# A change to a kernel

A Trainium2 kernel in raw Bass. Each change is traced through the code before it is run; then its result is given, and at the end why.

## The inputs

From the reference program:

~~~python
D_MODEL = 1024
BATCH = 1
SEQ = 256
DEPTH = 2
CHUNK = 64
N_MIXERS = 2
ROPE_THETA = 500000.0
EPS = 1e-6
A_HEADS = 16
A_KV_HEADS = 4
A_HEAD_DIM = 64
A_ROT = A_HEAD_DIM // 4
IDX_HEADS = 8
IDX_DIM = 64
IDX_ROT = IDX_DIM // 4
IDX_TOPK_MAX = 256
IDX_WEIGHT_SCALE = (IDX_HEADS ** -0.5) * (IDX_DIM ** -0.5)
A_QBLK = CHUNK
A_IN = A_HEADS * A_HEAD_DIM + 2 * A_KV_HEADS * A_HEAD_DIM + IDX_HEADS * IDX_DIM + IDX_DIM + IDX_HEADS
B_HEADS = 16
B_NOPE = 64
B_ROPE = 32
B_V = 64
B_Q_LORA = 384
B_KV_LORA = 256
B_QBLK = 128
B_IN = B_Q_LORA + B_KV_LORA + B_ROPE
D_FF = 4 * D_MODEL
N_A = (DEPTH + 1) // 2
N_B = DEPTH // 2
N_META = 16
POOL_WINDOWS = (2, 4, 8, 16)
N_POOL_GROUPS = len(POOL_WINDOWS)
POOL_GROUP = D_MODEL // N_POOL_GROUPS
DIFF_HEAD_DIM = 64
DIFF_HEADS = D_MODEL // (2 * DIFF_HEAD_DIM)
D_FF_2 = 256 * ((8 * D_MODEL // 3 + 255) // 256)
Q_BLOCK = 128
N_POOL_LAYERS = (DEPTH + 1) // 2
N_ATTN_LAYERS = DEPTH // 2
_drawn_inputs = setup_inputs
def setup_inputs(seed=0):
    out = dict(first_inputs(seed))
    for name, value in second_inputs(seed + 1).items():
        if name != "x":
            out[name + "_2"] = value
    return out
def setup_inputs(seed=0):
    import zlib
    import numpy as np
    out = dict(_drawn_inputs(seed))
    spreads = {}
    factors = {'b_q_norm': 8.0,
     'b_kv_norm': 8.0,
     'ffn_norm_post_2': 3.556,
     'mix_norm_post_2': 2.851,
     'attn_lambda_q1_2': 5.519,
     'attn_lambda_k1_2': 5.336,
     'attn_lambda_q2_2': 7.352,
     'attn_subln_2': 5.179}
    for name, (base, spread) in spreads.items():
        noise = np.random.default_rng([zlib.crc32(name.encode()), seed]).standard_normal(out[name].shape)
        drawn = base * np.exp(spread * noise) if base else spread * noise
        out[name] = __import__('jax').numpy.asarray(drawn.astype(out[name].dtype))
    for name, factor in factors.items():
        out[name] = (out[name] * factor).astype(out[name].dtype)
    return out
~~~

## The kernel

This version passes the check below. Parts that the changes do not touch are left out, as marked.

~~~python
from contextlib import ExitStack
import math
import numpy as np
import concourse.bass as bass
from concourse import mybir
F32 = mybir.dt.float32
F32R = mybir.dt.float32r
I32 = mybir.dt.int32
ACT = mybir.ActivationFunctionType
ALU = mybir.AluOpType
AX = mybir.AxisListType
ds = bass.ds
P = 128
D = 1024
KD = D // P
SEQ = 256
META = 16
T2 = SEQ + META
CHUNK = 64
TOPK = 64
EPS = 1e-6
THETA = 500000.0
A_HEADS, A_KV, HD = 16, 4, 64
A_ROT = HD // 4
IDX_HEADS = 8
IDX_SCALE = (IDX_HEADS ** -0.5) * (HD ** -0.5)
A_SCALE = HD ** -0.5
Q_COLS, KV_COLS, QI_COLS = A_HEADS * HD, A_KV * HD, IDX_HEADS * HD
B_HEADS, B_NOPE, B_ROPE, B_V = 16, 64, 32, 64
B_QK = B_NOPE + B_ROPE
# ... lines 31 to 33 left out
D_FF = 4 * D
KF = D_FF // P
D_FF2 = 256 * ((8 * D // 3 + 255) // 256)
KF2 = D_FF2 // P
WINDOWS = (2, 4, 8, 16)
DIFF_HEADS = 8
# ... lines 40 to 42 left out
NEG = -1e30
TAKEN = -3e38
SINGLES = [(k, k + 1) for k in range(KD)]
PAIRS = [(k, k + 2) for k in range(0, KD, 2)]
C_ID = 0
C_INVA = C_ID + P
C_INVB = C_INVA + 1
C_RA = C_INVB + 1
C_RB = C_RA + P
C_CHUNK = C_RB + B_QK
C_CAUSAL = C_CHUNK + 2 * SEQ
C_ALL = C_CAUSAL + 2 * T2
# ... lines 55 to 58 left out
GAIN = {}
# ... lines 60 to 104 left out
class Counts:
    def __init__(self):
        self.n = {}
    def add(self, name, k=1):
        self.n[name] = self.n.get(name, 0) + k
        return self.n[name]
    def get(self, name):
        return self.n.get(name, 0)
class Gemm:
    def __init__(self, name, sizes, units, reader="dve_evac", dmas=None):
        self.name, self.sizes, self.units, self.reader = name, sizes, units, reader
        self.dmas = dmas or [1] * len(sizes)
def plan():
    def mlp(i):
        return [Gemm(f"mlp_up{i}", [KD * 256] * (KF // 2), KF // 2), Gemm(f"mlp_down{i}", [16 * P] * (KD * 2), KD)]
# ... lines 120 to 126 stand in the diff
        Gemm("b_out", [KD * 256] * 4, 4), *mlp(1),
        *ffn(0), Gemm("pool", [8 * 256], 4, "act_evac"), *ffn(1),
# ... lines 129 to 134 left out
        g.c0, g.u0, g.r0 = chunk, unit, read[g.reader]
        g.before = dict(read)
# ... lines 137 to 143 left out
def two_blocks_kernel(nc, A, consts, window, out):
    G, SIZES, LANDED = plan()
    N_CHUNKS = len(SIZES)
    ctx = ExitStack()
    with ctx:
        def sb(name, shape, dt=F32):
            return ctx.enter_context(nc.sbuf_tensor(name, shape, dt))
        def sem(name):
            return ctx.enter_context(nc.semaphore(name))
        cursor = [(nc.sbuf_base + 63) // 64 * 64]
        def place(name, shape, dt=F32, offset=None):
            size = 4 * int(np.prod(shape[1:]))
            if offset is None:
                offset = cursor[0]
                cursor[0] += (size + 31) // 32 * 32
                assert cursor[0] <= nc.sbuf_usable_end, name
            return nc.alloc_sbuf_tensor_at(name, shape, dt, offset=offset)
# ... lines 161 to 164 left out
        XH = place("xg_high", [P, KD, T2], F32R)
        XL = place("xg_low", [P, KD, T2], F32R)
        F = place("mixer_out", [P, KD, T2])
        cst = place("constants", [P, C_ALL])
        winv = place("window_inverse", [P, len(WINDOWS), T2])
        ones = place("ones", [P, P])
        eps = place("epsilon", [P, 1])
        gain = place("gains", [P, N_VEC_A + N_VEC_B])
        squares = place("squares", [P, KD, T2])
        sq = [squares[:, 2 * i:2 * i + 2] for i in range(2)]
        sqsum = place("square_sum", [P, T2])
# ... lines 176 to 178 left out
        rstd = place("rstd", [P, T2])
        ta = [place(f"evac_a{i}", [P, 2, T2]) for i in range(2)]
        tb = [place(f"evac_b{i}", [P, 2, T2]) for i in range(2)]
        cosA, sinA, cosB, sinB = (place(n, [P, SEQ]) for n in ("cos_a", "sin_a", "cos_b", "sin_b"))
        lam = place("lambda_cols", [P, 8])
        rowsum = place("row_sums", [P, 4, 2])
# ... lines 185 to 190 stand in the diff
        region_end = cursor[0]
        sub = [region]
        def alias(name, shape, dt=F32):
            t = place(name, shape, dt, offset=sub[0])
            sub[0] += 4 * int(np.prod(shape[1:]))
            assert sub[0] <= region_end, name
            return t
        Sm = [alias(f"scores{i}", [P, 2, T2]) for i in range(2)]
# ... lines 199 to 202 left out
        qA = alias("a_q", [P, 8, SEQ])
        kA = alias("a_k", [P, 2, SEQ])
# ... lines 205 to 211 stand in the diff
        top8 = alias("a_top8", [P, 8])
        sub[0] = per_layer
# ... lines 214 to 241 left out
        vF = F
        ident = cst[:, C_ID:C_ID + P]
        rotA, rotB = cst[:, C_RA:C_RA + P], cst[0:B_QK, C_RB:C_RB + B_QK]
        acc = [ctx.enter_context(nc.psum_tensor(f"acc{i}", [P, 2, 512], F32)) for i in range(2)]
        sp = [ctx.enter_context(nc.psum_tensor(f"spare{i}", [P, 2, 512], F32)) for i in range(2)]
        normps = sp[1][:, 1]
        rstd2 = place("rstd_second", [P, T2])
        names = """x_in meta_in vec_in const_in window_in pos_in lambda_in w_landed0 w_landed1 w_high w_low w_used
# ... lines 250 to 256 stand in the diff
        block = ctx.enter_context(nc.Block())
        @block.sync
        def _(sp_):
            def load_chunk(c, src, it=None, per=0, parts=None):
                if c >= 2 or it is not None:
                    sp_.wait_ge(S["w_low"], at(c - 1, it, per))
# ... lines 263 to 267 left out
                else:
                    k = src.shape[1]
                    wide = sum(n for _, n in parts)
# ... lines 271 to 292 left out
            def ffn(n):
                up, down = G[f"ffn_up{n}"], G[f"ffn_down{n}"]
# ... lines 295 to 304 left out
            w = rows(A["a_w_in"][0])
            c, qi0 = G["a_in"].c0, Q_COLS + 2 * KV_COLS
# ... lines 307 to 318 stand in the diff
            for j, (a, b) in enumerate(((0, 256), (256, 512), (512, 672))):
                load_chunk(G["b_in"].c0 + j, w[:, :, a:b])
            straight("q_up", A["b_w_q_up"][0], 4 * B_QK)
            for j in range(4):
                c = G["kv_up"].c0 + j
                sp_.wait_ge(S["w_low"], c - 1)
# ... lines 325 to 348 left out
        def _(pool):
# ... lines 350 to 356 left out
        def _(pe):
            n = Counts()
            def begin(g, but=0):
                for name, value in g.before.items():
                    if value:
                        pe.wait_ge(S[name], value - (but if name == "dve_evac" else 0))
            def wait_unit(g, j, it=None, per=0):
                if j >= 2:
                    pe.wait_ge(S[g.reader], at(g.r0 + j - 1, it, per))
            def three(dst, high_w, low_w, high, low, first, last):
                pe.matmul(dst, high_w, high, start=first, stop=False)
                pe.matmul(dst, high_w, low, start=False, stop=False)
# ... lines 369 to 386 stand in the diff
                            w, rows_ = tiles(c, k, m)
                        ins = three(acc[u % 2][0:rows_, m, 0:T], *w, XH[:, k, T0:T0 + T], XL[:, k, T0:T0 + T],
                                    k == 0, k == KD - 1)
                ins.then_inc(S["w_used"], 1)
            def xg_waits(groups):
                waits = [None] * KD
                for a, b in groups:
                    waits[a] = (S["xg_ready"], n.add("xg_ready"))
                return waits
# ... lines 396 to 399 left out
            def turn_rope(g, j, rows_, tiles, rot):
                u = g.u0 + j
                pe.wait_ge(S["dve_evac"], g.r0 + j + 1)
                pe.matmul(sp[0][0:rows_, u % 2, 0:tiles * SEQ], rot, ta[u % 2][0:rows_, 0:tiles, 0:SEQ],
                          start=True, stop=True).then_inc(S["rope_turned"], 1)
            def down(g, T, K, chunks):
                kc = K // chunks
                def unit(j, it=None):
# ... lines 408 to 410 left out
                    for q in range(chunks):
# ... lines 412 to 419 left out
                        ins.then_inc(S["w_used"], 1)
                begin(g, but=1)
                pe.wait_ge(S["hid_ready"], n.get("hid_ready") - 1)
                unit(0)
                begin(g)
                unit(1)
# ... lines 426 to 433 stand in the diff
                with pe.Fori(0, g.units // 2 - 1) as i:
                    for j in range(2, 4):
# ... lines 436 to 446 stand in the diff
                done = n.get("v_ready")
                q = 0
                for t0, nt in token_tiles:
                    for first in range(0, tiles, 4):
                        if q >= 4:
                            pe.wait_ge(S["v_ready"], done + q - 3)
                        for m in range(first, min(first + 4, tiles)):
                            ins = pe.transpose(sp[(q // 2) % 2][0:nt, q % 2, (m - first) * P:(m - first + 1) * P],
                                               src[:, m, t0:t0 + nt], ident)
# ... lines 456 to 466 stand in the diff
                def turn_probs(p):
                    pe.wait_ge(S[probs_by], n.add(probs_by))
# ... lines 469 to 474 left out
                def make_out(p):
# ... lines 476 to 478 left out
                    tiles = prob_tiles(pieces[p][0])
# ... lines 480 to 519 left out
            for k in range(KD):
                ins = pe.transpose(sp[0][:, 0, k * META:(k + 1) * META], meta_rows[:, k * P:(k + 1) * P],
                                   ident[0:META, 0:META])
            ins.then_inc(S["vec_turned"], 1)
# ... lines 524 to 574 stand in the diff
            mlp(0)
            g = G["b_in"]
            begin(g)
            wide(g, 0, META, SEQ, xg_waits(SINGLES))
            sum_squares(SEQ, KD)
            wide(g, 1, META, SEQ)
            def latent_and_key(c, k, m):
# ... lines 582 to 588 stand in the diff
                for t, (dst, weights) in enumerate(tiles(u)):
# ... lines 590 to 592 left out
                ins.then_inc(S["w_used" if last else "part_full"], 1)
# ... lines 594 to 616 left out
            for j in range(8):
# ... lines 618 to 620 left out
                def keys(u, c=c):
# ... lines 622 to 629 left out
            pe.wait_ge(S["q_ready"], n.add("q_ready"))
# ... lines 631 to 633 left out
            attention([(i, m) for m in range(8) for i in range(2)],
                      lambda i, m: [(qB[0:B_QK, 2 * m + c, i * P:(i + 1) * P],
                                     kB[0:B_QK, 2 * m + c, 0:(i + 1) * P]) for c in range(2)],
                      halves,
# ... lines 638 to 652 stand in the diff
                pe.wait_ge(S["xg_ready"], n.add("xg_ready"))
                wait_unit(g, j)
                for m in range(2):
                    for k in range(2):
                        a = (2 * j + k) * 256 + m * P
# ... lines 658 to 668 stand in the diff
            before = 2 * len(pieces)
            def turn_values(q):
                i, half = q // 2, q % 2
                nt = META if i == 2 else P
                pe.wait_ge(S["dve_evac"], g.r0 + 4)
                if q >= 4:
                    pe.wait_ge(S["v_ready"], n.get("v_ready") + q - 3)
# ... lines 676 to 679 left out
            def make_scores(p):
                i, h = pieces[p]
                nk, d0 = (i + 1) * P + META, i * P + META
# ... lines 683 to 713 left out
            pe.wait_ge(S["dve_evac"], g.r0 + 9)
# ... lines 715 to 718 left out
            N = len(pieces)
            for p in range(N + 2):
# ... lines 721 to 729 stand in the diff
                    if i == 0:
                        pe.wait_ge(S["exp_done"], before + N)
                    for k in range(4):
# ... lines 733 to 743 stand in the diff
                    for k in range(4):
                        ins = pe.transpose(acc[i][:, halfk, k * P:(k + 1) * P],
                                           X[:, 4 * halfk + k, META + i * P:META + (i + 1) * P], ident)
                    ins.then_inc(S["y_turned"], 1)
        def unit_full(g, j):
            if g.name in ("q_up", "kv_up", "pool"):
                per_chunk = g.units // len(g.sizes)
                if j % per_chunk < per_chunk - 1:
                    done = {"q_up": 0, "kv_up": 4, "pool": 8}[g.name]
                    return S["part_full"], done + j // per_chunk * (per_chunk - 1) + j % per_chunk + 1
                return S["w_used"], g.c0 + j // per_chunk + 1
            chunks = len(g.sizes) // g.units
            return S["w_used"], g.c0 + (j + 1) * chunks
        @block.scalar
        def _(act):
            n = Counts()
            def link(ins):
                ins.then_inc(S["act_step"], 1)
                act.wait_ge(S["act_step"], n.add("act_step"))
            def split(c, it=None, per=0):
                if c >= N_CHUNKS:
                    return
                act.wait_ge(S[f"w_landed{c % 2}"], at(LANDED[c], it, 8 * per))
                if c >= 2:
                    act.wait_ge(S["w_used"], at(c - 1, it, per))
                act.activation(whi[c % 2][:, 0:SIZES[c]], raw[c % 2][:, 0:SIZES[c]], ACT.Copy).then_inc(S["w_high"], 1)
# ... lines 770 to 774 left out
            def make_squares(a, b, T0, T, width, src):
                act.activation(squares[:, a:b, 0:T], src[:, a:b, T0:T0 + T], ACT.Square,
                               scale=width ** -0.5).then_inc(S["sq_made"], 1)
# ... lines 778 to 790 left out
            def residual(g, gcol, then):
                for j in range(4):
                    if j < 3:
                        split(g.c0 + j + 2)
                    act.wait_ge(S["dve_evac"], g.r0 + j + 1)
                    make_squares(2 * j, 2 * j + 2, META, SEQ, D, X)
                n.add("squares")
                act.wait_ge(S["w_used"], g.c0 + 4)
# ... lines 799 to 808 stand in the diff
                def unit(j, it=None):
# ... lines 810 to 813 left out
                    act.wait_ge(S["dve_evac"], at(g.r0 + j + 1, it, 2))
                    act.activation(tb[par][:, :, 0:SEQ], ta[par][:, :, 0:SEQ], ACT.Square).then_inc(S["act_step"], 1)
# ... lines 816 to 905 left out
            def copy_v(dst):
                for q, (pieces, d) in enumerate(dst):
                    act.wait_ge(S["v_turned"], n.add("v_turned"))
                    act.activation(d, pieces, ACT.Copy).then_inc(S["v_ready"], 1)
# ... lines 910 to 969 left out
            for r, (sn, hf) in enumerate(((sinA, half[0]), (sinB, half[1]))):
                act.wait_ge(S["angle_ready"], r + 1)
                act.activation(sn[:], ang[r][:], ACT.Sin)
                act.activation(hf[:], ang[r][:], ACT.Sin, scale=0.5).then_inc(S["half_ready"], 1)
# ... lines 974 to 977 left out
            split(1)
# ... lines 979 to 995 stand in the diff
            mlp(0, GAIN["attn_norm"] + KD)
# ... lines 997 to 1005 left out
            for j in range(4):
                split(G["q_up"].c0 + j + 2)
                if j == 0:
# ... lines 1009 to 1014 stand in the diff
            residual(G["b_out"], GAIN["mlp_norm"] + KD, G["mlp_up1"].c0 + 1)
# ... lines 1016 to 1030 left out
            for j in range(4):
                sem_, value = unit_full(g, j)
                act.wait_ge(sem_, value)
                bank = acc[(g.u0 + j) % 2]
# ... lines 1035 to 1124 left out
        def _(dve):
# ... lines 1126 to 1128 left out
            def link(ins):
                ins.then_inc(S["dve_step"], 1)
                dve.wait_ge(S["dve_step"], n.add("dve_step"))
            def split(c, it=None, per=0):
                if c >= N_CHUNKS:
                    return
                dve.wait_ge(S["w_high"], at(c + 1, it, per))
                s = slice(0, SIZES[c])
                dve.tensor_tensor(wlo[c % 2][:, s], raw[c % 2][:, s], whi[c % 2][:, s].bitcast(F32), ALU.subtract)\
                    .then_inc(S["w_low"], 1)
            def unit_wait(g, j, it=None, per=0):
                sem_, value = unit_full(g, j)
                dve.wait_ge(sem_, at(value, it, per))
            def across(v, tiles):
                return v.unsqueeze(1).to_broadcast([v.shape[0], tiles, v.shape[1]])
# ... lines 1144 to 1186 left out
            def newton(dst, g_, v, s):
                link(dve.scalar_tensor_tensor(s, g_, -0.5, v, ALU.mult, ALU.mult))
                link(dve.tensor_tensor(s, s, g_, ALU.mult))
                link(dve.scalar_tensor_tensor(dst, s, 1.5, g_, ALU.add, ALU.mult))
            def scaled(g, j, dst, rows_, tiles, r, T, it=None, per=0):
                unit_wait(g, j, it, per)
                return dve.tensor_tensor(dst, acc[(g.u0 + j) % 2][0:rows_, 0:tiles, 0:T],
                                         across(r[0:rows_, 0:T], tiles), ALU.mult)
            def rope(u, rows_, tiles, cos, sin, dst, last=None):
                dve.wait_ge(S["rope_turned"], n.add("rope_turned"))
                x = ta[u % 2][0:rows_, 0:tiles, 0:SEQ]
                turned = sp[0][0:rows_, u % 2, 0:tiles * SEQ].rearrange("p (k t) -> p k t", k=tiles)
                dve.tensor_tensor(tb[0][0:rows_, 0:tiles, 0:SEQ], x, across(cos[0:rows_], tiles), ALU.mult)
                link(dve.tensor_tensor(tb[1][0:rows_, 0:tiles, 0:SEQ], turned, across(sin[0:rows_], tiles), ALU.mult))
                ins = dve.tensor_tensor(dst, tb[0][0:rows_, 0:tiles, 0:SEQ], tb[1][0:rows_, 0:tiles, 0:SEQ], ALU.add)
                if last:
                    ins.then_inc(S[last], 1)
                    dve.wait_ge(S[last], n.add(last))
                else:
                    link(ins)
            def rope_unit(g, j, rows_, tiles, r):
                scaled(g, j, ta[(g.u0 + j) % 2][0:rows_, 0:tiles, 0:SEQ], rows_, tiles, r, SEQ)\
                    .then_inc(S["dve_evac"], 1)
                dve.wait_ge(S["dve_evac"], g.r0 + j + 1)
# ... lines 1211 to 1216 left out
                    dve.tensor_tensor(x, x, acc[(g.u0 + j) % 2][:, :, 0:SEQ], ALU.add).then_inc(S["dve_evac"], 1)
# ... lines 1218 to 1295 left out
            def ffn(i, T0, T, signal="x_ready", gcol=None):
# ... lines 1297 to 1310 left out
                    dve.tensor_tensor(a, acc[(g.u0 + j + 1) % 2][:, :, 0:T], q, ALU.mult).then_inc(S["dve_evac"], 1)
# ... lines 1312 to 1345 left out
                    unit(j)
                n.add("squares", KD)
# ... lines 1348 to 1354 stand in the diff
                    nk = keys(i)
                    s = Sm[p % 2][:, :, 0:nk]
                    dve.wait_ge(S["s_full"], s0 + p + 1)
                    if p >= 2:
                        dve.wait_ge(S["exp_done"], e0 + p - 1)
                    link(dve.scalar_tensor_tensor(s, sp[p % 2][:, :, 0:nk], scale, across(mask(i), 2), ALU.mult,
                                                  ALU.add))
                    dve.tensor_reduce(rowneg[:, p % 4], s, AX.X, ALU.max, negate=True).then_inc(S["s_read"], 1)
                N = len(pieces)
# ... lines 1364 to 1369 stand in the diff
                        outs(p - 3, *pieces[p - 3], o0)
                n.add("s_full", N)
                n.add("exp_done", N)
                n.add("o_full", N)
            def outs_of(heads):
                def outs(p, i, m, o0):
                    link(dve.reciprocal(rowinv[:, p % 4], rowsum[:, p % 4]))
                    dve.wait_ge(S["o_full"], o0 + p + 1)
                    dst = heads(O[:, i, :], m)
                    src = acc[1][:, p % 2, 0:2 * HD].rearrange("p (c d) -> p c d", c=2)
                    dve.tensor_tensor(dst, src, rowinv[:, p % 4].unsqueeze(2).to_broadcast([P, 2, HD]), ALU.mult)\
                        .then_inc(S["o_read"], 1)
                return outs
# ... lines 1383 to 1435 left out
            dve.wait_ge(S["lam_exp"], 1)
# ... lines 1437 to 1467 stand in the diff
                        score[:, i, 0:nk]
                    ins = dve.scalar_tensor_tensor(score[:, i, 0:nk], Sm[q % 2][:, c, 0:nk],
                                                   wiA[:, i, 2 * m + c:2 * m + c + 1], add_to, ALU.mult, ALU.add)
                    if c == 0:
# ... lines 1472 to 1490 stand in the diff
            g = G["b_in"]
            variance(SEQ)
            refine(rstd, SEQ)
            for j in range(2):
                scaled(g, j, F[:, 2 * j:2 * j + 2, 0:SEQ], P, 2, rstd, SEQ).then_inc(S["dve_evac"], 1)
# ... lines 1496 to 1526 left out
            for j in range(8):
                if j % 2 == 0:
                    h = 2 * j
                    unit_wait(g, j)
                    bank = acc[(g.u0 + j) % 2][0:B_NOPE].rearrange("p m (h t) -> p (m h) t", h=2)
                    dve.tensor_tensor(kB[0:B_NOPE, h:h + 4, :], bank, across(rstd2[0:B_NOPE, 0:SEQ], 4), ALU.mult)\
                        .then_inc(S["dve_evac"], 1)
                else:
# ... lines 1535 to 1542 stand in the diff
            variance(SEQ)
# ... lines 1544 to 1608 left out
                dve.tensor_tensor(dst, src, across(r, 2), ALU.mult).then_inc(S["dve_evac"], 1)
# ... lines 1610 to 1709 left out
~~~

## The check

Each version is built for the chip and then run in the instruction-level simulator with its race detector on. The run must end, and the outputs must be finite and agree with the reference within bounds. A version can fail by a data race, a semaphore race, a deadlock, NaN or inf, wrong values, a read of memory that it has not written, or a refusal by the build. The simulator fills memory that was never written with NaN and refuses most reads of bytes that still belong to an earlier tile.

## Change 1, to the kernel above

~~~diff
--- before.py
+++ after.py
@@ -120,7 +120,8 @@
     def ffn(i):
         return [Gemm(f"ffn_up{i}", [KD * 256] * KF2, KF2), Gemm(f"ffn_down{i}", [KF2 * P] * KD, KD, "act_evac")]
     gemms = [
-        Gemm("a_in", [KD * 256] * 2 + [KD * 136] + [KD * 256] * 6, 9, dmas=[1, 1, 3, 4, 4, 4, 4, 1, 1]),
+        Gemm("a_in", [KD * 256] * 2 + [KD * P] + [KD * (KV_COLS + IDX_HEADS)] + [KD * 256] * 5, 9,
+             dmas=[1, 1, 2, 2, 1, 4, 4, 4, 4]),
         Gemm("a_out", [KD * 256] * 4, 4), *mlp(0),
         Gemm("b_in", [KD * 256] * 2 + [KD * 160], 3),
         Gemm("q_up", [KQL * 4 * B_QK] * 4, 8), Gemm("kv_up", [KKV * 4 * P] * 4, 8, dmas=[2 * KKV] * 4),
@@ -185,6 +186,8 @@
         rowneg = place("row_neg_max", [P, 4, 2])
         rowinv = place("row_inverse", [P, 4, 2])
         rowmix = place("row_mix", [P, 4])
+        tokvar, tokguess, tokstep, tokrstd = (place(n, [P, 2]) for n in ("token_variance", "token_guess",
+                                                                         "token_step", "token_rstd"))
         region = cursor[0]
         HH = place("hidden_high", [P, KF * SEQ], F32R)
         HL = place("hidden_low", [P, KF * SEQ], F32R)
@@ -205,7 +208,6 @@
         vA = alias("a_v", [P, 2, KV_COLS])
         qiA = alias("a_qi", [P, 4, SEQ])
         kiA = alias("a_ki", [P, SEQ])
-        wiF = alias("a_wi_features", [P, SEQ])
         wiA = alias("a_wi", [P, 2, IDX_HEADS])
         score = alias("a_score", [P, 2, SEQ])
         hide = alias("a_hide", [P, 2, SEQ])
@@ -250,7 +252,7 @@
             dve_evac act_evac part_full ones_set ident_in gain_ready xrow_turned vec_turned x_ready xg_high
             xg_ready sq_made sq_read norm_sum log_made guess_made dve_step act_step hid_high hid_ready
             gate_silu rope_turned kr_ready kr_spread angle_ready half_ready lam_ready lam_exp v_turned
-            v_ready wi_in wi_turned wi_ready idx_full idx_relu idx_read s_full s_read exp_done probs_ready
+            v_ready rope_raw rope_read rope_done idx_full idx_relu idx_read s_full s_read exp_done probs_ready
             pt_full pt_ready o_full o_read o_all o_turned oT_high oT_ready q_ready c_var c_guess pool_ready
             y_ready y_turned y_rows out_done""".split()
         S = {n: sem(n) for n in names}
@@ -307,12 +309,12 @@
             ki0 = qi0 + QI_COLS
             for j in range(2):
                 load_chunk(c + j, w[:, :, qi0 + 256 * j:qi0 + 256 * (j + 1)])
-            load_chunk(c + 2, w, parts=[(ki0, HD), (ki0, HD), (ki0 + HD, IDX_HEADS)])
+            load_chunk(c + 2, w, parts=[(ki0, HD), (ki0, HD)])
+            load_chunk(c + 3, w, parts=[(Q_COLS + KV_COLS, KV_COLS), (ki0 + HD, IDX_HEADS)])
+            load_chunk(c + 4, w[:, :, Q_COLS:Q_COLS + KV_COLS])
             for j in range(4):
                 h = 8 * (j // 2) + 2 * (j % 2)
-                load_chunk(c + 3 + j, w, parts=[(x * HD, HD) for x in (h, h + 4, h + 1, h + 5)])
-            load_chunk(c + 7, w[:, :, Q_COLS:Q_COLS + KV_COLS])
-            load_chunk(c + 8, w[:, :, Q_COLS + KV_COLS:Q_COLS + 2 * KV_COLS])
+                load_chunk(c + 5 + j, w, parts=[(x * HD, HD) for x in (h, h + 4, h + 1, h + 5)])
             straight("a_out", A["a_w_out"][0], 256)
             mlp(0)
             w = rows(A["b_w_in"][0])
@@ -369,18 +371,27 @@
                 return pe.matmul(dst, low_w, high, start=False, stop=last)
             def cols(c, a, b):
                 return whi[c % 2][:, a:b], wlo[c % 2][:, a:b]
-            def sum_squares(T, groups):
+            def sum_squares(T, groups, tokens=False):
                 pe.wait_ge(S["sq_read"], n.add("sq_read", groups))
+                if tokens:
+                    for i in range(2):
+                        pe.matmul(sp[1][:, 0, i:i + 1], sqsum[:, i * P:(i + 1) * P], ones[:, 0:1],
+                                  start=True, stop=True)
                 pe.matmul(normps[:, 0:T], ones[:], sqsum[:, 0:T], start=True, stop=True)\
                     .then_inc(S["norm_sum"], 1)
-            def wide(g, j, T0, T, ready=None, it=None, per=0, tiles=None):
+            def keep_busy(bank, times, width=512):
+                for _ in range(times):
+                    pe.matmul(bank[:, 0:width], ones[:], cst[:, 0:width], start=True, stop=True)
+            def wide(g, j, T0, T, ready=None, it=None, per=0, tiles=None, M=2, between=None):
                 c, u = g.c0 + j, g.u0 + j
                 pe.wait_ge(S["w_low"], at(c + 1, it, per))
                 wait_unit(g, j, it, per)
                 for k in range(KD):
                     if ready is not None and ready[k] is not None:
                         pe.wait_ge(*ready[k])
-                    for m in range(2):
+                    if between and k in between:
+                        between[k]()
+                    for m in range(M):
                         if tiles is None:
                             w, rows_ = cols(c, k * 256 + m * P, k * 256 + (m + 1) * P), P
                         else:
@@ -426,8 +437,11 @@
                 with pe.Fori(0, KD // 2 - 1) as i:
                     for j in range(2, 4):
                         unit(j, i)
-            def up(g, T0, T, groups, outputs):
+            def up(g, T0, T, groups, outputs, idle, again=0):
                 begin(g)
+                keep_busy(sp[0][:, 0], idle)
+                for _ in range(again):
+                    pe.matmul(sp[0][:, 0], HH[:, 0:P], HH[:, 0:512], start=True, stop=True)
                 wide(g, 0, T0, T, xg_waits(groups))
                 sum_squares(T, 1)
                 wide(g, 1, T0, T)
@@ -436,11 +450,12 @@
                         wide(g, j, T0, T, it=i, per=2)
                 n.add("hid_ready", outputs)
             def mlp(layer):
-                up(G[f"mlp_up{layer}"], META, SEQ, PAIRS, KF // 2)
+                up(G[f"mlp_up{layer}"], META, SEQ, PAIRS, KF // 2, 3)
                 down(G[f"mlp_down{layer}"], SEQ, KF, 2)
             def ffn(i, T0, T):
-                up(G[f"ffn_up{i}"], T0, T, PAIRS, KF2 // 2)
+                up(G[f"ffn_up{i}"], T0, T, PAIRS, KF2 // 2, *((0, 28) if i == 2 else (7, 0)))
                 down(G[f"ffn_down{i}"], T, KF2, 1)
+                keep_busy(sp[0][:, 0], 1)
                 sum_squares(T, KD)
             def turn_v(g, tiles, token_tiles, src=vF):
                 pe.wait_ge(S["dve_evac"], g.r0 + g.units)
@@ -456,11 +471,13 @@
                         ins.then_inc(S["v_turned"], 1)
                         q += 1
                 pe.wait_ge(S["v_ready"], n.add("v_ready", q))
-            def attention(pieces, scores, prob_tiles, values, probs_by):
+            def attention(pieces, scores, prob_tiles, values, probs_by, later=None):
                 s0, t0, o0 = n.get("s_read"), n.get("pt_ready"), n.get("o_read")
                 def make_scores(p):
                     if p >= 2:
                         pe.wait_ge(S["s_read"], s0 + p - 1)
+                    if later and p == later[0]:
+                        pe.wait_ge(*later[1])
                     for c, (q, k) in enumerate(scores(*pieces[p])):
                         ins = pe.matmul(sp[p % 2][:, c, 0:k.shape[1]], q, k, start=True, stop=True)
                     ins.then_inc(S["s_full"], 1)
@@ -524,51 +541,71 @@
             g = G["a_in"]
             pe.wait_ge(S["const_in"], 16)
             pe.wait_ge(S["ones_set"], 1)
-            wide(g, 0, META, SEQ, xg_waits(PAIRS))
-            sum_squares(SEQ, 1)
-            wide(g, 1, META, SEQ)
-            turn_rope(g, 0, P, 2, rotA)
-            def key_and_weights(c, k, m):
-                a = k * 136 + m * P
-                return cols(c, a, a + (P if m == 0 else IDX_HEADS)), (P if m == 0 else IDX_HEADS)
-            wide(g, 2, META, SEQ, tiles=key_and_weights)
-            turn_rope(g, 1, P, 2, rotA)
-            for j in range(3, 7):
-                wide(g, j, META, SEQ)
-                turn_rope(g, j - 1, P, 1 if j == 3 else 2, rotA)
-            wide(g, 7, META, SEQ)
-            turn_rope(g, 6, P, 2, rotA)
-            wide(g, 8, META, SEQ)
-            turn_rope(g, 7, P, 2, rotA)
-            pe.wait_ge(S["wi_in"], 1)
-            for i in range(2):
-                ins = pe.transpose(sp[1][:, 0, i * IDX_HEADS:(i + 1) * IDX_HEADS],
-                                   wiF[0:IDX_HEADS, i * P:(i + 1) * P], ident[0:IDX_HEADS, 0:IDX_HEADS])
-            ins.then_inc(S["wi_turned"], 1)
-            pe.wait_ge(S["q_ready"], n.add("q_ready"))
-            turn_v(g, 2, [(0, P), (P, P)])
-            for q in range(8):
+            keep_busy(sp[0][:, 1], 6)
+            def turn_raw(r, u, tiles):
+                pe.wait_ge(S["rope_raw"], r + 1)
+                if r >= 2:
+                    pe.wait_ge(S["rope_read"], r - 1)
+                pe.matmul(sp[0][:, r % 2, 0:tiles * SEQ], rotA, ta[r % 2][:, 0:tiles, 0:SEQ], start=True, stop=True)\
+                    .then_inc(S["rope_turned"], 1)
+            def index_logits(q):
                 i, m = q // 4, q % 4
-                if q == 1:
-                    pe.wait_ge(S["wi_ready"], 1)
-                if q >= 2:
-                    pe.wait_ge(S["idx_relu"], q - 1)
+                if q == 0:
+                    pe.wait_ge(S["rope_done"], 3)
+                else:
+                    pe.wait_ge(S["idx_relu"], q)
                 for c in range(2):
                     r = slice(c * HD, (c + 1) * HD)
-                    ins = pe.matmul(sp[q % 2][:, c, 0:(i + 1) * P], qiA[r, m, i * P:(i + 1) * P],
+                    ins = pe.matmul(sp[1][:, c, 0:(i + 1) * P], qiA[r, m, i * P:(i + 1) * P],
                                     kiA[r, 0:(i + 1) * P], start=True, stop=True)
                 ins.then_inc(S["idx_full"], 1)
-            pe.wait_ge(S["idx_relu"], 8)
+            def key_twice(c, k, m):
+                return cols(c, k * P, (k + 1) * P), P
+            def values_by_token(j):
+                c, u, wide_ = g.c0 + j, g.u0 + j, KV_COLS + IDX_HEADS
+                pe.wait_ge(S["w_low"], c + 1)
+                wait_unit(g, j)
+                for i in range(2):
+                    t = slice(META + i * P, META + (i + 1) * P)
+                    for k in range(KD):
+                        if i == 0 and k == 4:
+                            turn_raw(2, 2, 1)
+                        hw, lw = cols(c, k * wide_, (k + 1) * wide_)
+                        dst = acc[u % 2][:, i, 0:wide_]
+                        pe.matmul(dst, XH[:, k, t], hw, start=k == 0, stop=False)
+                        pe.matmul(dst, XH[:, k, t], lw, start=False, stop=False)
+                        ins = pe.matmul(dst, XL[:, k, t], hw, start=False, stop=k == KD - 1)
+                ins.then_inc(S["w_used"], 1)
+            wide(g, 0, META, SEQ, xg_waits(PAIRS))
+            sum_squares(SEQ, 1, tokens=True)
+            wide(g, 1, META, SEQ, between={4: lambda: turn_raw(0, 0, 2)})
+            wide(g, 2, META, SEQ, tiles=key_twice, M=1, between={6: lambda: turn_raw(1, 1, 2)})
+            values_by_token(3)
+            wide(g, 4, META, SEQ, between={6: lambda: index_logits(0)})
+            index_logits(1)
+            pe.wait_ge(S["v_ready"], n.add("v_ready"))
+            wide(g, 5, META, SEQ, between={2: lambda: index_logits(2), 4: lambda: turn_raw(3, 4, 2),
+                                           6: lambda: index_logits(3)})
+            wide(g, 6, META, SEQ, between={2: lambda: index_logits(4), 4: lambda: turn_raw(4, 5, 2)})
+            index_logits(5)
+            wide(g, 7, META, SEQ, between={4: lambda: turn_raw(5, 6, 2), 6: lambda: index_logits(6)})
+            wide(g, 8, META, SEQ, between={2: lambda: index_logits(7), 4: lambda: turn_raw(6, 7, 2)})
+            turn_raw(7, 8, 2)
+            n.add("rope_turned", 8)
             def halves(i):
                 return [(c, k * P, P) for c in range(2) for k in range(i + 1)]
+            pe.wait_ge(S["idx_relu"], 8)
+            pe.wait_ge(S["rope_done"], 7)
             begin(G["a_out"])
-            attention([(i, m) for m in range(8) for i in range(2)],
+            keep_busy(acc[0][:, 0], 2)
+            attention([(i, m) for i in range(2) for m in range(8)],
                       lambda i, m: [(qA[c * HD:(c + 1) * HD, m, i * P:(i + 1) * P],
                                      kA[c * HD:(c + 1) * HD, m // 4, 0:(i + 1) * P]) for c in range(2)],
                       halves,
                       lambda i, m, c, kt, nk: vA[:, kt, (2 * (m // 4) + c) * HD:(2 * (m // 4) + c + 1) * HD],
-                      "exp_done")
+                      "exp_done", (2, (S["rope_done"], 8)))
             turn_out("o_read", n.get("o_read"))
+            keep_busy(acc[0][:, 0], 2)
             g = G["a_out"]
             for j in range(4):
                 wide(g, j, META, SEQ, oT_waits() if j == 0 else None)
@@ -582,7 +619,9 @@
                 a = k * 160 + m * B_NOPE
                 return cols(c, a, a + (P if m == 0 else B_QK)), (P if m == 0 else B_QK)
             wide(g, 2, META, SEQ, tiles=latent_and_key)
+            keep_busy(sp[0][:, (g.u0 + 1) % 2], 3)
             turn_rope(g, 2, B_QK, 1, rotB)
+            keep_busy(sp[0][:, (g.u0 + 1) % 2], 2)
             def latent_unit(g, j, last, tiles, k0, KK, rows_, it=None):
                 u = g.u0 + j
                 wait_unit(g, j)
@@ -638,15 +677,19 @@
                       lambda i, m, c, kt, nk: vB[:, kt, (2 * m + c) * B_V:(2 * m + c + 1) * B_V],
                       "exp_done")
             turn_out("o_read", n.get("o_read"))
+            keep_busy(acc[0][:, 0], 2)
             g = G["b_out"]
             for j in range(4):
                 wide(g, j, META, SEQ, oT_waits() if j == 0 else None)
             mlp(1)
+            keep_busy(sp[0][:, 0], 1)
             sum_squares(SEQ, KD)
             ffn(0, 0, T2)
+            keep_busy(sp[0][:, 0], 13)
             sum_squares(T2, 1)
             g = G["pool"]
             begin(g)
+            keep_busy(sp[0][:, 0], 17)
             pe.wait_ge(S["w_low"], g.c0 + 1)
             for j in range(4):
                 u = g.u0 + j
@@ -658,11 +701,13 @@
                         ins = three(acc[u % 2][:, m, 0:T2], *cols(g.c0, a, a + P), XH[:, 2 * j + k, :],
                                     XL[:, 2 * j + k, :], k == 0, k == 1)
                 ins.then_inc(S["w_used" if j == 3 else "part_full"], 1)
+            keep_busy(sp[0][:, 0], 6)
             sum_squares(T2, 4)
             ffn(1, 0, T2)
             ffn(2, 0, T2)
             g = G["qkv"]
             begin(g)
+            keep_busy(sp[0][:, 0], 7)
             wide(g, 0, 0, T2, xg_waits(PAIRS))
             sum_squares(T2, 1)
             pieces = [(i, h) for i in range(2) for h in range(DIFF_HEADS)]
@@ -721,9 +766,12 @@
                 if 2 <= p + 1 < N and p:
                     make_scores(p + 1)
                 if 1 <= p <= N:
+                    if p >= 2:
+                        keep_busy(acc[0][:, (p - 1) % 2], 1, 128)
                     turn_probs(p - 1)
                 if p >= 2:
                     make_out(p - 2)
+            keep_busy(acc[0][:, 0], 4)
             for i in range(2):
                 for half in range(2):
                     pe.wait_ge(S["o_all"], 1 if i == 0 else 2 + half)
@@ -733,11 +781,14 @@
                         ins = pe.transpose(sp[i][:, half, k * P:(k + 1) * P],
                                            O[:, i, (4 * half + k) * P:(4 * half + k + 1) * P], ident)
                     ins.then_inc(S["o_turned"], 1)
+            keep_busy(acc[0][:, 0], 2)
             g = G["w_o"]
             for j in range(4):
                 wide(g, j, META, SEQ, oT_waits() if j == 0 else None)
+            keep_busy(sp[0][:, 0], 2)
             sum_squares(SEQ, 4)
             ffn(3, META, SEQ)
+            keep_busy(sp[0][:, 0], 8)
             pe.wait_ge(S["y_ready"], 4)
             for i in range(2):
                 for halfk in range(2):
@@ -799,10 +850,14 @@
                 for a, b in PAIRS:
                     high_parts(a, b, gcol, META, SEQ, X)
                 split(then)
-            def root(T):
+            def root(T, tokens=False):
                 act.wait_ge(S["norm_sum"], n.add("norm_sum"))
+                if tokens:
+                    act.activation(tokguess[:], sp[1][:, 0, 0:2], ACT.Ln, bias=eps[:])
                 act.activation(guess[:, 0:T], normps[:, 0:T], ACT.Ln, bias=eps[:]).then_inc(S["log_made"], 1)
                 act.wait_ge(S["log_made"], n.add("log_made"))
+                if tokens:
+                    act.activation(tokguess[:], tokguess[:], ACT.Exp, scale=-0.5)
                 act.activation(guess[:, 0:T], guess[:, 0:T], ACT.Exp, scale=-0.5).then_inc(S["guess_made"], 1)
             def mlp(layer, gcol):
                 g = G[f"mlp_up{layer}"]
@@ -979,17 +1034,38 @@
             act.wait_ge(S["lam_ready"], 1)
             act.activation(lam[:, 2:4], lam[:, 0:2], ACT.Exp).then_inc(S["lam_exp"], 1)
             g = G["a_in"]
-            root(SEQ)
-            for j in range(9):
-                split(g.c0 + j + 2)
-            copy_v([(sp[0][:, i, 0:KV_COLS], vA[:, i, :]) for i in range(2)])
-            for q in range(8):
+            root(SEQ, tokens=True)
+            def rope_copy(r, j, tiles):
+                sem_, value = unit_full(g, j)
+                act.wait_ge(sem_, value)
+                if r >= 2:
+                    act.wait_ge(S["rope_turned"], r - 1)
+                    act.wait_ge(S["dve_evac"], g.r0 + (j - 1 if r in (2, 5, 6, 7) else j - 2))
+                act.activation(ta[r % 2][:, 0:tiles, 0:SEQ], acc[(g.u0 + j) % 2][:, 0:tiles, 0:SEQ], ACT.Copy)\
+                    .then_inc(S["rope_raw"], 1)
+            def index_relu(q):
                 act.wait_ge(S["idx_full"], q + 1)
                 if q >= 2:
                     act.wait_ge(S["idx_read"], q - 1)
                 nk = (q // 4 + 1) * P
-                act.activation(Sm[q % 2][:, :, 0:nk], sp[q % 2][:, :, 0:nk], ACT.Relu).then_inc(S["idx_relu"], 1)
-            pieces = [(i, m) for m in range(8) for i in range(2)]
+                act.activation(Sm[q % 2][:, :, 0:nk], sp[1][:, :, 0:nk], ACT.Relu).then_inc(S["idx_relu"], 1)
+            for j in range(3):
+                rope_copy(j, j, 1 if j == 2 else 2)
+                split(g.c0 + j + 2)
+            split(g.c0 + 5)
+            sem_, value = unit_full(g, 3)
+            act.wait_ge(sem_, value)
+            act.wait_ge(S["dve_evac"], g.r0 + 4)
+            for i in range(2):
+                ins = act.activation(vA[:, i, :], acc[(g.u0 + 3) % 2][:, i, 0:KV_COLS], ACT.Identity,
+                                     scale=tokrstd[:, i:i + 1])
+            ins.then_inc(S["v_ready"], 1)
+            for j in range(4, 9):
+                rope_copy(j - 1, j, 2)
+                split(g.c0 + j + 2)
+                for q in {4: (0, 1, 2), 5: (3, 4), 6: (5, 6), 7: (7,)}.get(j, ()):
+                    index_relu(q)
+            pieces = [(i, m) for i in range(2) for m in range(8)]
             attention(pieces, lambda i: (i + 1) * P, lambda i: [(0, 2 * (i + 1), P)], None)
             out_high()
             residual(G["a_out"], GAIN["mlp_norm"], G["mlp_up0"].c0 + 1)
@@ -1009,6 +1085,7 @@
                     root(SEQ)
             for j in range(4):
                 split(G["kv_up"].c0 + j + 2)
+            pieces = [(i, m) for m in range(8) for i in range(2)]
             copy_v([(sp[i][:, h, :], vB[:, i, h * 512:(h + 1) * 512]) for i in range(2) for h in range(2)])
             attention(pieces, lambda i: (i + 1) * P, lambda i: [(0, 2 * (i + 1), P)], None)
             out_high()
@@ -1348,7 +1425,7 @@
                 variance(T)
                 refine(rstd, T)
                 post_norm(T0, T, signal, gcol)
-            def attention(pieces, scale, keys, mask, outs, combine=None):
+            def attention(pieces, scale, keys, mask, outs, combine=None, beside=None):
                 s0, e0, o0 = n.get("s_full"), n.get("exp_done"), n.get("o_full")
                 def scores(p):
                     i = pieces[p][0]
@@ -1364,6 +1441,8 @@
                 for p in range(N + 3):
                     if p < N:
                         scores(p)
+                    if beside:
+                        beside(p)
                     if combine and 1 <= p <= N:
                         combine(p - 1, e0)
                     if outs and p >= 3:
@@ -1437,31 +1516,27 @@
             link(dve.tensor_tensor(lam[:, 4:5], lam[:, 3:4], lam[:, 2:3], ALU.subtract))
             link(dve.tensor_scalar(lam[:, 5:6], lam[:, 4:5], LAMBDA_INIT, None, ALU.subtract))
             refine(rstd, SEQ)
-            kinds = [(qiA[:, 0:2], 2), (qiA[:, 2:4], 2), (kiA[:].unsqueeze(1), 1)] + \
-                    [(qA[:, 2 * j:2 * j + 2], 2) for j in range(4)] + [(kA[:], 2)]
-            for j in range(9):
-                if j == 8:
-                    scaled(g, 8, vF[:, 0:2, 0:SEQ], P, 2, rstd, SEQ).then_inc(S["dve_evac"], 1)
-                elif j == 2:
-                    unit_wait(g, 2)
-                    dve.scalar_tensor_tensor(wiF[0:IDX_HEADS, :], acc[(g.u0 + 2) % 2][0:IDX_HEADS, 1, 0:SEQ],
-                                             IDX_SCALE, rstd[0:IDX_HEADS, 0:SEQ], ALU.mult, ALU.mult)\
-                        .then_inc(S["wi_in"], 1)
-                    rope_unit(g, 2, P, 1, rstd)
-                else:
-                    rope_unit(g, j, P, kinds[j][1], rstd)
-                split(g.c0 + j + 2)
-                if j:
-                    dst, tiles = kinds[j - 1]
-                    rope(j - 1, P, tiles, cosA, sinA, dst, "q_ready" if j == 8 else None)
-            for q in range(8):
+            link(dve.tensor_scalar(tokvar[:], sp[1][:, 0, 0:2], EPS, None, ALU.add))
+            newton(tokrstd[:], tokguess[:], tokvar[:], tokstep[:])
+            dve.tensor_tensor(cosA[:], cosA[:], rstd[:, 0:SEQ], ALU.mult)
+            link(dve.tensor_tensor(sinA[:], sinA[:], rstd[:, 0:SEQ], ALU.mult))
+            def times_cos(r, j, tiles):
+                dve.wait_ge(S["rope_raw"], r + 1)
+                if r >= 2:
+                    dve.wait_ge(S["rope_done"], r - 1)
+                dve.tensor_tensor(tb[r % 2][:, 0:tiles, 0:SEQ], ta[r % 2][:, 0:tiles, 0:SEQ],
+                                  across(cosA[:], tiles), ALU.mult).then_inc(S["dve_evac"], 1)
+            def add_turned(r, tiles, dst):
+                dve.wait_ge(S["rope_turned"], r + 1)
+                part = sq[r % 2][:, 0:tiles, 0:SEQ]
+                dve.tensor_tensor(part, sp[0][:, r % 2, 0:tiles * SEQ].rearrange("p (k t) -> p k t", k=tiles),
+                                  across(sinA[:], tiles), ALU.mult).then_inc(S["rope_read"], 1)
+                dve.wait_ge(S["rope_read"], r + 1)
+                dve.wait_ge(S["dve_evac"], g.r0 + r + (1 if r < 3 else 2))
+                dve.tensor_tensor(dst, tb[r % 2][:, 0:tiles, 0:SEQ], part, ALU.add).then_inc(S["rope_done"], 1)
+            def index_score(q):
                 i, m = q // 4, q % 4
                 nk = (i + 1) * P
-                if q == 0:
-                    dve.wait_ge(S["wi_turned"], 1)
-                    dve.tensor_copy(wiA[:], sp[1][:, 0, 0:2 * IDX_HEADS].rearrange("p (i h) -> p i h", i=2))\
-                        .then_inc(S["wi_ready"], 1)
-                    dve.wait_ge(S["wi_ready"], 1)
                 dve.wait_ge(S["idx_relu"], q + 1)
                 for c in range(2):
                     add_to = cst[:, C_CHUNK + i * SEQ:C_CHUNK + i * SEQ + nk] if m == 0 and c == 0 else \
@@ -1472,19 +1547,68 @@
                         link(ins)
                 ins.then_inc(S["idx_read"], 1)
                 dve.wait_ge(S["idx_read"], q + 1)
-            for i in range(2):
+            def select(i, a, b):
                 s = score[:, i, 0:(i + 1) * P]
-                for _ in range(TOPK // 8):
+                for _ in range(a, b):
                     link(dve.max(top8[:], s))
                     link(dve.match_replace(s, top8[:], s, TAKEN))
-                link(dve.tensor_scalar(hide[:, i, 0:(i + 1) * P], s, TAKEN / 2, NEG, ALU.is_gt, ALU.mult))
-            pieces = [(i, m) for m in range(8) for i in range(2)]
-            def beside(o, m):
+                if b == TOPK // 8:
+                    link(dve.tensor_scalar(hide[:, i, 0:(i + 1) * P], s, TAKEN / 2, NEG, ALU.is_gt, ALU.mult))
+            times_cos(0, 0, 2)
+            split(g.c0 + 2)
+            add_turned(0, 2, qiA[:, 0:2])
+            times_cos(1, 1, 2)
+            split(g.c0 + 3)
+            add_turned(1, 2, qiA[:, 2:4])
+            times_cos(2, 2, 1)
+            split(g.c0 + 4)
+            add_turned(2, 1, kiA[:].unsqueeze(1))
+            unit_wait(g, 3)
+            for i in range(2):
+                ins = dve.tensor_scalar(wiA[:, i, :], acc[(g.u0 + 3) % 2][:, i, KV_COLS:KV_COLS + IDX_HEADS],
+                                        tokrstd[:, i:i + 1], IDX_SCALE, ALU.mult, ALU.mult)
+            ins.then_inc(S["dve_evac"], 1)
+            dve.wait_ge(S["dve_evac"], g.r0 + 4)
+            split(g.c0 + 5)
+            times_cos(3, 4, 2)
+            index_score(0)
+            split(g.c0 + 6)
+            index_score(1)
+            add_turned(3, 2, kA[:])
+            index_score(2)
+            times_cos(4, 5, 2)
+            split(g.c0 + 7)
+            index_score(3)
+            add_turned(4, 2, qA[:, 0:2])
+            select(0, 0, 2)
+            times_cos(5, 6, 2)
+            index_score(4)
+            split(g.c0 + 8)
+            index_score(5)
+            add_turned(5, 2, qA[:, 2:4])
+            select(0, 2, 4)
+            times_cos(6, 7, 2)
+            index_score(6)
+            split(g.c0 + 9)
+            index_score(7)
+            add_turned(6, 2, qA[:, 4:6])
+            select(0, 4, TOPK // 8)
+            times_cos(7, 8, 2)
+            add_turned(7, 2, qA[:, 6:8])
+            n.add("rope_turned", 8)
+            pieces = [(i, m) for i in range(2) for m in range(8)]
+            def side_by_side(o, m):
                 return o[:, 2 * m * HD:(2 * m + 2) * HD].rearrange("p (c d) -> p c d", c=2)
             def four_apart(o, m):
                 eight = o[:, 512 * (m // 4):512 * (m // 4 + 1)].rearrange("p (c r d) -> p c r d", c=2, r=4)
                 return eight[:, :, m % 4]
-            attention(pieces, A_SCALE, lambda i: (i + 1) * P, lambda i: hide[:, i, 0:(i + 1) * P], outs_of(four_apart))
+            def beside_scores(p):
+                if p < TOPK // 8:
+                    select(1, p, p + 1)
+                if p == TOPK // 8:
+                    split(g.c0 + 10)
+            attention(pieces, A_SCALE, lambda i: (i + 1) * P, lambda i: hide[:, i, 0:(i + 1) * P], outs_of(four_apart),
+                      beside=beside_scores)
             out_low()
             residual(G["a_out"], GAIN["mlp_norm"], G["mlp_up0"].c0 + 1)
             mlp(0, GAIN["attn_norm"] + KD)
@@ -1535,8 +1659,9 @@
                     m = j - 1
                     scaled(g, j, vF[:, m:m + 2, 0:SEQ], P, 2, rstd2, SEQ).then_inc(S["dve_evac"], 1)
                     split(g.c0 + j // 2 + 2)
+            pieces = [(i, m) for m in range(8) for i in range(2)]
             attention(pieces, B_SCALE, lambda i: (i + 1) * P,
-                      lambda i: cst[:, C_CHUNK + i * SEQ:C_CHUNK + i * SEQ + (i + 1) * P], outs_of(beside))
+                      lambda i: cst[:, C_CHUNK + i * SEQ:C_CHUNK + i * SEQ + (i + 1) * P], outs_of(side_by_side))
             out_low()
             residual(G["b_out"], GAIN["mlp_norm"] + KD, G["mlp_up1"].c0 + 1)
             mlp(1, None)
~~~

### Trace

1. The diff in order.
- Plan: `a_in` chunk sizes become 2048, 2048, 1024, 2112 and 5×2048, with new DMA counts.
- Memory: `tokvar`, `tokguess`, `tokstep` and `tokrstd` are added; `wiF` goes.
- Semaphores: `rope_raw rope_read rope_done` replace the three `wi_*` ones.
- Sync: new order of parts, with values plus index weights in chunk 3, keys in chunk 4 and queries in 5 to 8.
- PE helpers: `sum_squares(tokens)` writes `sp[1][:, 0, 0:2]`; `keep_busy` writes scratch banks; `wide` gains `M` and `between`; `attention` gains `later`.
- PE `a_in`: `turn_raw` uses `sp[0][:, r % 2]`, `index_logits` uses both banks of `sp[1]`, and `values_by_token` uses `acc[1]` if u0 is 0. Filler matmuls appear in later layers.
- ACT: token root, `rope_copy` into `ta`, `index_relu`, and values straight into `vA`.
- DVE: `cosA` and `sinA` are multiplied by `rstd`; `times_cos`, `add_turned`, `index_score` and `select` are interleaved; `beside` runs in attention; pieces are reordered and restored for layer B.

2. Sizes. 8·(256+8) = 2112 elements for chunk 3. `KF2 * P` is 22·128 = 2816, so a larger chunk already exists. The `raw` declaration is left out, but it must hold 2816. The matmul output of 264 fp32 fits a 2 KiB bank. The DMA list 1,1,2,2,1,4,4,4,4 agrees with the parts loaded.

3. Token statistics. Two single-column matmuls with `start=True` share a bank. The PSUM page of the Trainium skill says such a start clears bits, not data, and neither column accumulates later, so column 0 keeps its value. `norm_sum` rises on the later `normps` matmul. ACT reads both after it, `log_made` separates Ln from Exp, and `refine` precedes the DVE read. `newton(tokrstd, tokguess, tokvar, tokstep)` has the argument order of its definition.

4. Counts of `dve_evac` in `a_in`: `times_cos(0..2)` give 1 to 3, `wiA` gives 4, `times_cos(3..7)` give 5 to 9. `rope_copy(r)` overwrites `ta[r % 2]` and needs `times_cos(r-2)`. For r=2, j-1=1. For r=3, j=4, j-2=2. For r=4, j-2=3. For r=5, j=6, j-1=5. For r=7, j=8, j-1=7. All match. `rope_turned >= r-1` covers the PE reader of the same slot.

5. Is `acc` safe? Unit j waits for `dve_evac` r0+j-1, raised by the consumer of unit j-2. That consumer follows `rope_raw`, hence ACT's read. Unit 3 is read by DVE and then, behind `dve_evac >= r0+4`, by ACT; unit 5 also waits for `v_ready`. No bank is shared at one moment.

6. Deadlock walk. Start: `turn_raw(0)` at k=4 of unit 1 needs `rope_raw` 1, which ACT gives after unit 0. DVE `split(c0+2)` needs ACT's split, which follows `rope_copy(0)`.
Middle: unit 5 needs `w_low` c0+6, from DVE `split(c0+5)` after `wiA`; its k=6 `index_logits(3)` needs `idx_relu` 3. ACT's q=2 needs `idx_read` 1, from `index_score(0)`, which follows `times_cos(3)` and thus only unit 4.
End: unit 8 at k=2 needs `idx_relu` 7, given by ACT's q=6 at j=6, which needs `idx_read` 5 from `index_score(4)`, which follows `times_cos(5)` and unit 6. Every producer precedes; no cycle appears.

7. `sp[1]` for the index: q=0 waits for `rope_done` 3, after DVE's reads of the norm banks; later q wait for `idx_relu` q. `tb` and `sq`: `times_cos(r)` waits for `rope_done` r-1, so the add of r-2 has finished with both slots. These close.

8. `select`: rows i=0 are complete after `index_score(3)`, and `select(0,0,2)` follows it. For i=1, `beside_scores` runs rounds 0 to 7 at p=0..7, writing `hide[:, 1]` at p=7; the first i=1 piece is p=8. The order holds.

9. The rope's PSUM slots. `turn_raw(r)` waits for `rope_read >= r-1`, so turn 7 waits for 6, which protects turn 5's data in bank 1. Who protects turn 7's own data? It is `pe.matmul(sp[0][:, r % 2, 0:tiles * SEQ]...)`, that is all 512 columns of `sp[0][:, 1]`. Its reader is DVE's `add_turned(7, 2, qA[:, 6:8])`, which raises `rope_read` and `rope_done` to 8.

10. PE after turn 7 waits for `idx_relu` 8 (unit 8, k=2), then `rope_done` 7 (`add_turned(6)`), then `begin(G["a_out"])`. That last wait takes `dve_evac` to 9, raised by `times_cos(7)`, which stands before `add_turned(7)` in DVE's stream. None of the three covers the read of `sp[0][:, 1]`. Then come two fillers into `acc[0][:, 0]` and the attention.

11. `make_scores(0)`: `p >= 2` is false and `later[0]` is 2, so it does not wait. It loops c over 0 and 1 and writes `sp[p % 2][:, c, 0:k.shape[1]]`, here `sp[0][:, 0, 0:128]` and `sp[0][:, 1, 0:128]`. The second lands on turn 7's data. The wait `(2, (S["rope_done"], 8))` comes two pieces late: it protects `qA[:, 6:8]`, not this bank.

12. Could other ordering save it? DVE's `scores(0)` follows `add_turned(7)`, but that is the consumer of the scores; it does not hold the PE write back. DVE starts its read only at `rope_turned` 8, raised by the matmul just ahead of PE's fillers. Before the change `q_ready`, raised by the last rope add, stood before the next use of the spare banks. The middle of `attention` (lines 480 on) is left out; the visible `make_scores` has no other wait. Two engines in one bank and quadrant are also the PSUM page's collision case.

13. Remaining places, briefly. `sp[1]` at piece 1 is covered by `idx_relu` 8. The heads of pieces 0 and 1 are covered by `rope_done` 7. `keep_busy(acc[0][:, (p - 1) % 2], 1, 128)` reuses the bank of p-3, whose copy-out `make_out(p-3)` presumably already awaited one trip earlier; the line is left out. The 28 `HH` matmuls in `ffn(2)` read values that `ffn(1)` wrote, after PE's own down pass. The first `keep_busy` waits for `const_in` and `ones_set`.

14. Weighing. The index and evacuation pipelines count correctly, and no hang is seen. The uncovered access is the PE write of scores 0 into `sp[0][:, 1]` against DVE's read in `add_turned(7)`. No printed semaphore orders them, so the race detector should report it at the start of layer A's attention, before any output is compared. The forecast is a data race.

Verdict before the run: it fails with a data race (chance of passing: 10 in 100).

### Result

The version failed with a data race.

~~~text
PsumBankConflict: PSUM bank conflict (core 0): PE WRITE(spare0) and the earlier DVE READ(spare0) both use PSUM bank 5, partitions 0-31, and nothing orders them: the earlier instruction is DVE instruction #125 and engine PE is only synchronized with DVE instructions through #124.
Prior Instruction I-9239 : DVE TensorTensor wait:S[rope_turned]>=8 out=[dt.float32@squares_64_set+544:[[2176, 128], [272, 2], [1, 256]]] in=[dt.float32@spare0_set+512:[[1024, 128], [1, 512]], dt.float32@sin_a_75_set:[[256, 128], [0, 2], [1, 256]]] op=AluOpType.mult  update:S[rope_read]++1
Current Instruction I-1139 :  PE Matmult out=[dt.float32@spare0_set+512:[[1024, 128], [1, 128]]] in=[dt.float32@a_k_97_set+32768:[[512, 64], [1, 128]], dt.float32@a_q_96_set+131072:[[2048, 64], [1, 128]]] start_tensor_calc=True stop_tensor_calc=True tile_size=(64, 128) tile_position=(64, 0)  update:S[s_full]++1
~~~

## Trying a fix

Step 11 found it. I-1139 is `make_scores(0)` with c = 1, PE writing `spare0` bank 5; I-9239, DVE #125, is the multiply of `add_turned(7)`, still reading there. PE knows DVE only through #124, so it must wait for `rope_read` 8.

~~~diff
--- before.py
+++ after.py
@@ -597,4 +597,5 @@
             pe.wait_ge(S["idx_relu"], 8)
             pe.wait_ge(S["rope_done"], 7)
+            pe.wait_ge(S["rope_read"], 8)
             begin(G["a_out"])
             keep_busy(acc[0][:, 0], 2)
~~~

DVE's multiply raises `rope_read` to 8 when its read of the bank ends, so the first scores follow it. PE issues turn 7 before waiting, and the DVE work ahead of that read needs only earlier PE work; no cycle arises. `later` still protects `qA[:, 6:8]`. The count stops at 8. The remaining risk is a second fault that the first hid: attention with `beside`, the later fillers, or the values, none of which the run reached. Chance of passing: 79 in 100.

The patched version passed the check.

The pass confirms that the missing wait was the fault; the patched version was not run on a chip. The patch cures it. It gives up the overlap of that read with the two fillers into `acc[0][:, 0]`, which do not need it. The same wait could stand after them, or `later` could begin at piece 0, which would make the first scores wait for the add as well. Neither of these was run.

## Why change 1 failed

The deciding rule is the Trainium skill's PSUM page's: two engines must not be in one bank and quadrant at once. Before the change `q_ready`, raised by the last rope add, stood before `sp[0]` was used again. By that page a chip on which the two accesses overlap in time raises `PSUM_COLLISION` and may read wrong data. The fillers only delay the write and order nothing, so a chip is exposed too.

The trace in hindsight. The verdict was right, and steps 9 to 12 decided it. One side remark is false: step 12 says that `q_ready` stood before the next use of the spare banks, but the old code's two `pe.transpose` calls into `sp[1][:, 0]` came before that wait. It held for `sp[0]`, the tensor in question, so the verdict does not depend on it.

Step 10's value of 9 for `begin` rests on the left-out counting in `plan`. Step 12 admitted that part of `attention` is unseen, and the message shows no wait there ordering this pair. Step 13 presumed the wait in `make_out`; that line stays unseen, but the patched version keeps the same filler and the check accepts it.

The counts in step 4 (1, 2, 3, 5, 6, 7 for r=2 to 7) and the walk in step 6 hold, and the patched version runs with them unchanged.

To carry over. When a completion wait is moved later so that early pieces can start, list every buffer it guarded: the operand needed late may be covered while the PSUM bank reused at once by the first piece is not.
